# A change to a kernel

A Trainium2 kernel in raw Bass. Each change is traced through the code before it is run; then its result is given, and at the end why.

## The inputs

From the reference program:

~~~python
D_MODEL = 1024
BATCH = 1
SEQ = 256
DEPTH = 2
D_MIX = 2 * D_MODEL
SSD_WIDTH = D_MIX // 2
SSD_HEAD_DIM = 64
SSD_HEADS = SSD_WIDTH // SSD_HEAD_DIM
SSD_GROUPS = 2
SSD_STATE = 64
SSD_CONV = 4
SSD_CHUNK = 128
D_XBC = SSD_WIDTH + 2 * SSD_GROUPS * SSD_STATE
D_SSD_IN = SSD_WIDTH + D_XBC + SSD_HEADS
MLSTM_WIDTH = D_MIX // 4
MLSTM_HEAD_DIM = 128
MLSTM_HEADS = MLSTM_WIDTH // MLSTM_HEAD_DIM
MLSTM_CONV = 4
MLSTM_CHUNK = 128
D_MLSTM_IN = 2 * MLSTM_WIDTH + 2 * MLSTM_HEADS
RWKV_WIDTH = D_MIX // 4
RWKV_HEAD_DIM = 64
RWKV_HEADS = RWKV_WIDTH // RWKV_HEAD_DIM
RWKV_DECAY_RANK = 64
RWKV_AAA_RANK = 64
RWKV_GATE_RANK = 128
D_RWKV_IN = 3 * RWKV_WIDTH + RWKV_DECAY_RANK + RWKV_AAA_RANK + RWKV_GATE_RANK
D_IN = D_SSD_IN + D_MLSTM_IN + D_RWKV_IN
D_FF = 2816
FFN_HALF = 0.5
EPS = 1e-6
RWKV_GN_EPS = 64e-5
_first_inputs = first_inputs
_narrow_inputs = first_inputs
CTX_LEN = 256
GRID_W = 64
N_MIXERS = 2
FFN_DIM = 2816
N_FOURIER_GROUPS = 4
RET_HEADS = 4
N_MOD = 9
def setup_inputs(seed=0):
    out = dict(first_inputs(seed))
    for name, value in second_inputs(seed + 1).items():
        if name != "x":
            out[name + "_2"] = value
    return out
def setup_inputs(seed=0):
    import zlib
    import numpy as np
    out = dict(_drawn_inputs(seed))
    spreads = {}
    factors = {'ctx_2': 7.327,
     'c_ctx_2': 6.366,
     'ada_b_2': 8.0,
     'norm_g_2': 8.0,
     'final_g_2': 7.871,
     'four_b_2': 64.0,
     'ret_decay_2': 7.111}
    for name, (base, spread) in spreads.items():
        noise = np.random.default_rng([zlib.crc32(name.encode()), seed]).standard_normal(out[name].shape)
        drawn = base * np.exp(spread * noise) if base else spread * noise
        out[name] = jnp.asarray(drawn.astype(out[name].dtype))
    for name, factor in factors.items():
        out[name] = (out[name] * factor).astype(out[name].dtype)
    return out
~~~

## The kernel

This version passes the check below. Parts that the changes do not touch are left out, as marked.

~~~python
from contextlib import ExitStack
import numpy as np
import concourse.bass as bass
from concourse import mybir
F32 = mybir.dt.float32
F32R = mybir.dt.float32r
ALU = mybir.AluOpType
ACT = mybir.ActivationFunctionType
AX = mybir.AxisListType.X
P = 128
DECAY = float(np.exp(-0.5))
COLS1 = [("n1", 8), ("nm", 8), ("n2", 8), ("cw", 56), ("cb", 14), ("sn", 8), ("mn", 4), ("mu", 14),
         ("w0", 4), ("a0", 4), ("kk", 4), ("ka", 4), ("rk", 4), ("lw", 4), ("lb", 4)]
NCOL1 = sum(n for _, n in COLS1)
NCOLS = 2 * NCOL1 + 2 * 24 + 2 * 72 + 32
MASKS = ["ident", "tri", "ones", "negT", "neg", "bones", "l2", "l2t", "l4", "l8", "l16", "l32", "l64", "i2"]
RAW = 8
# ... lines 18 to 23 stand in the diff
        self.sem, self.n, self.at, self.counting = sem, 0, {}, True
class Part:
    def __init__(self, line, who):
        self.line, self.who = line, who
    def mark(self, *key):
        line = self.line
        line.n += 1
        if line.counting:
            line.at[(self.who, *key)] = line.at[(self.who, "end")] = line.n
        return line.sem, 1
    def __getitem__(self, key):
        key = (self.who, *key) if isinstance(key, tuple) else (self.who, key)
        return self.line.sem, self.line.at.get(key, 1) if self.line.counting else self.line.at[key]
    def ran(self):
        return (self.who, "end") in self.line.at
class Loads:
    def __init__(self, sem, count=1):
        self.sem, self.all = sem, (sem, 16 * count)
    def mark(self):
        return self.sem, 16
class Counting:
    def matmul(self, *a, **k):
        return self
    transpose = activation = tensor_tensor = tensor_scalar = scalar_tensor_tensor = tensor_copy = matmul
    tensor_reduce = reciprocal = memset = tensor_tensor_scan = dma_start = then_inc = matmul
class Engine:
    def __init__(self, eng, chained):
        self.eng, self.chained, self.seen, self.before = eng or Counting(), chained, {}, None
        self.counting = eng is None
    def wait_ge(self, sem, n):
        if n > self.seen.get(sem.name, 0):
            self.seen[sem.name] = n
            if not self.counting:
                self.eng.wait_ge(sem, n)
    def __call__(self):
        if self.chained and self.before:
            self.wait_ge(*self.before)
        return self.eng
    def mark(self, part, *key):
        inc = part.mark(*key)
        self.before = part.line.sem, part.line.n
        return inc
def mm(p, o, l, r, start=True, stop=True):
    return p().matmul(o, l, r, start=start, stop=stop, skip_group_check=True)
def mm3(p, o, wh, wl, xh, xl, start, stop):
    mm(p, o, wh, xh, start, False)
    mm(p, o, wh, xl, False, False)
    return mm(p, o, wl, xh, False, stop)
def bc(a, n):
    return a.unsqueeze(1).broadcast_to([a.shape[0], n, a.shape[1]])
def bl(a, n):
    return a.unsqueeze(2).broadcast_to([a.shape[0], a.shape[1], n])
def v256(b):
    return b[:, :].rearrange("p (a b) -> p a b", b=256)
def v128(b):
    return b[:, :].rearrange("p (a b) -> p a b", b=128)
def v64(b):
    return b[:, :].rearrange("p (a b) -> p a b", b=64)
def half(c):
    return slice((c % 2) * 256, (c % 2) * 256 + 256)
class Map:
    def __init__(self, nc, at, over=""):
        self.nc, self.at, self.name = nc, at, over
    def take(self, name, *shape, dt=F32):
        t = self.nc.alloc_sbuf_tensor_at(self.name + name, [P, *shape], dt, offset=self.at)
        self.at += (4 * int(np.prod(shape)) + 31) // 32 * 32
        assert self.at <= END
        return t[tuple(ALL for _ in range(len(shape) + 1))]
    def over(self, name):
        return Map(self.nc, self.at, self.name + name)
    def split(self, name, *shape):
        return self.take(name + "_h", *shape, dt=F32R), self.take(name + "_l", *shape, dt=F32R)
class Core:
    def __init__(self, nc, A, ctx):
        self.nc, self.A, self.ctx = nc, A, ctx
        self.lines, self.stages, self.order, self.opening = {}, {}, [], {}
        m = Map(nc, (nc.sbuf_base + LINE - 1) // LINE * LINE)
        at = [m.at + 8192 * i for i in range(5)] + [END - 8192 * (2 + i) for i in range(RAW - 5)]
        m.at = at[4] + 8192
        self.raw = [Map(nc, at[i]).take(f"raw{i}", 2048) for i in range(RAW)]
        self.far = at[3]
        self.lo = [Map(nc, at[i]).take(f"lo{i}", 2048, dt=F32R) for i in range(RAW)]
# ... lines 106 to 118 left out
        m.at = (m.at + LINE) // 256 * 256 + LINE
        self.free, self.end = m.at, END
        self.hi.append(Map(nc, m.at).take("hi2", 2048, dt=F32R))
# ... lines 122 to 132 left out
        self.xa = [self.xt[:, t, :] for t in range(2)]
# ... lines 134 to 142 left out
    def at(self, offset, name, *shape):
        return Map(self.nc, self.free + offset).take(name, *shape)
    def split(self, offset, name, *shape):
        return Map(self.nc, self.free + offset).split(name, *shape)
    def area(self, his=2):
        return Map(self.nc, self.free + (8192 if his == 3 else 0))
    def col(self, l, name, i=0, n=1):
        at = l * NCOL1
# ... lines 151 to 155 left out
    def plan(self):
# ... lines 157 to 159 left out
        for pos, name in enumerate(self.order):
# ... lines 161 to 180 left out
        for pos, name in enumerate(self.order):
            ends[name, self.phase[pos]] = pos
        first = 0
        for w, (s, n, r, width, pos) in enumerate(self.weights):
            if n == 0 and s.spare is not None:
                self.hi.append(s.spare)
                self.hislot.append((len(self.hi) - 1, None))
                self.early[next(i for i, n in enumerate(used) if n + 4 > w)].append(w)
# ... lines 189 to 200 left out
            if before is not None:
                t, _, _, _, free = self.weights[before]
                if self.phase[free] >= t.phases - t.tail:
                    free = ends[t.key, t.phases - 1]
                    if t is not s and free > first:
                        first = max(first, ends[s.key, 0])
                first = max(first, free)
                assert free < pos
                if free == first:
# ... lines 210 to 229 left out
        before = self.hislot[w][1]
# ... lines 231 to 240 left out
        for src, width, s, _, i, _, before in self.tiles:
# ... lines 242 to 252 left out
    def run(self, name, e, split=None):
        going = {}
        for pos, which in enumerate(self.order):
# ... lines 256 to 258 left out
            for w in self.early[pos] if split else ():
                split(e, w)
            next(going[which], None)
            for w in self.late[pos] if split else ():
                split(e, w)
class Stage:
    phases, his, places, since, tail, spare, his_first, near, hold = 1, 0, 0, (), 1, None, 0, 5, {}
    def __init__(self, K, kind, who, after=()):
        self.K, self.after, self.tiles, self.mine, self.last_of = K, after, {}, [], {}
# ... lines 268 to 283 left out
class Setup(Stage):
# ... lines 285 to 290 left out
        K, A = self.K, self.K.A
# ... lines 292 to 301 left out
        K, A = self.K, self.K.A
# ... lines 303 to 311 left out
    def vector(self, v):
        v().memset(self.K.st[:, 500:501], -0.5).then_inc(*v.mark(self.dv, "half"))
# ... lines 314 to 317 left out
    def gpsimd(self, g):
        g.wait_ge(*self.dv["half"])
# ... lines 320 to 334 left out
        K = self.K
# ... lines 336 to 350 left out
class Norm(Stage):
    idle = None
    def __init__(self, K, who, before, rows, hs, xs, o, scale, bias=None, mod=None, turn=None):
        super().__init__(K, "norm", who)
        self.before, self.rows, self.hs, self.scale, self.bias, self.mod = before, rows, hs, scale, bias, mod
        self.xs, self.o = xs, o
# ... lines 357 to 363 left out
        at = 2 * (j % 4) if len(self.rows) == 2 else 2 + 2 * (j % 3)
# ... lines 365 to 371 left out
    def tensor(self, p):
        K = self.K
# ... lines 374 to 379 left out
        p.wait_ge(*self.dv["xs", self.turn[-1]])
        for j, pair in enumerate(self.pairs):
            for m, (c, s) in enumerate(pair):
# ... lines 383 to 385 left out
                for t in range(2):
                    p.wait_ge(*(self.dv if c < 4 else self.ac)["xs", 2 * s + t])
                    x = p().transpose(b[:, t * 128:(t + 1) * 128], self.xs[:, 2 * s + t, c * 128:(c + 1) * 128], K.ident)
                x.then_inc(*p.mark(self.pe, "tr", j, m))
        yield
    def scalar(self, a):
        halves = [slice(0, 512), slice(512, 1024)]
        for i, t in enumerate(self.turn):
            for h, c in enumerate(halves):
                for s in self.before:
                    s.row(a, t, h)
                a().activation(self.xs[:, t, c], self.rows[t][:, c], ACT.Square, scale=1.0 / 32,
# ... lines 398 to 404 left out
        for j, pair in enumerate(self.pairs):
# ... lines 406 to 416 left out
            a().activation(self.hs[0][self.part(j)], self.out(j), ACT.Copy).then_inc(*a.mark(self.ac, "hi", j))
        yield
    def scaled_act(self, a, t):
        a.wait_ge(*self.po["r", t])
        a().activation(self.xs[:, t, 512:1024], self.rows[t][:, 512:1024], ACT.Copy,
                       scale=self.r[:, t:t + 1]).then_inc(*a.mark(self.ac, "xs", t))
    def scaled_dve(self, v, t):
        v.wait_ge(*self.po["r", t])
        v().tensor_scalar(self.xs[:, t, 0:512], self.rows[t][:, 0:512], self.r[:, t:t + 1], None,
                          ALU.mult).then_inc(*v.mark(self.dv, "xs", t))
    def vector(self, v):
        for i, t in enumerate(self.turn):
# ... lines 429 to 437 left out
        for j, pair in enumerate(self.pairs):
# ... lines 439 to 451 left out
        K, at = self.K, 8 * (3 * j + 1)
# ... lines 453 to 455 left out
    def low(self, v, j):
        v.wait_ge(*self.ac["hi", j])
        v().tensor_tensor(self.hs[1][self.part(j)], self.out(j), self.hs[0][self.part(j)].bitcast(F32),
# ... lines 459 to 474 left out
        K = self.K
# ... lines 476 to 490 left out
        K = self.K
# ... lines 492 to 511 left out
class Gated:
    def __init__(self, gates, rows, rot):
        self.gates, self.rows, self.rot = gates, rows, rot
    def vector(self, v, s, k, t, h, bank):
        c = slice(h * 512, (h + 1) * 512)
        o = self.rot[:, h, :]
        self.gates.done(v)
        v().tensor_tensor(o, bank[:, :], self.gates.gb[:, t // 2, c], ALU.mult).then_inc(*v.mark(s.dv, "out", k, t, h))
# ... lines 520 to 523 left out
class Half:
    gates = None
# ... lines 526 to 536 left out
class Ffn(Stage):
    def __init__(self, K, who, norm, finish, gu, down, parts, nt, rot, hf):
        super().__init__(K, "ffn", who)
        self.norm, self.finish, self.parts, self.nt = norm, finish, parts, nt
        self.his, self.places = (3, 8) if nt == 2 else (2, 7)
        self.rot, self.hf, self.tail, self.loads = rot, hf, nt, ()
        ph, j, n = 0, 0, 0
        self.groups, self.hold = [], {}
        for k, count in enumerate(parts):
# ... lines 546 to 565 left out
        at = 4 * (k % 2) + 2 * (j % 2)
# ... lines 567 to 573 left out
    def tensor(self, p):
        K, nt, N, hs, hf = self.K, self.nt, 128 * self.nt, self.norm.hs, self.hf
        self.enter(p)
        n, J = 0, 0
        for k, count in enumerate(self.parts):
            for j in range(count):
# ... lines 580 to 586 left out
                for h, o in enumerate(self.pair(k, J)):
                    for c in range(8):
                        if J == 0:
                            self.norm.ready(p, c)
                        x = mm3(p, o, wh[:, c, h, :], wl[:, c, h, :], hs[0][:, c, 0:N], hs[1][:, c, 0:N], c == 0, c == 7)
# ... lines 592 to 596 left out
            if k == 0 and self.finish.gates:
                p.wait_ge(*self.finish.gates.rows.ac["row"])
            for group in self.groups[k]:
# ... lines 600 to 605 left out
                for at, ((i, chunk), t) in enumerate(order):
# ... lines 607 to 612 left out
                    for h in range(2):
                        c = slice(h * 512, (h + 1) * 512)
                        x = mm3(p, self.back(k, t, h)[:, :], hf[0][:, j, rows], hf[1][:, j, rows], wh[:, c], wl[:, c],
# ... lines 616 to 627 left out
    def scalar(self, a):
        N = 128 * self.nt
# ... lines 630 to 633 left out
        for k, count in enumerate(self.parts):
            for j in range(count):
                s = self.rot[:, J % 3, :]
# ... lines 637 to 644 left out
                a().activation(self.hf[0][:, j, 0:N], s, ACT.Copy).then_inc(*a.mark(self.ac, "hi", J))
# ... lines 646 to 654 left out
    def vector(self, v):
        N = 128 * self.nt
        self.enter(v)
        J = 0
        for k, count in enumerate(self.parts):
            for j in range(count):
                s = self.rot[:, J % 3, :]
# ... lines 662 to 665 left out
                v().tensor_tensor(self.hf[1][:, j, 0:N], s, self.hf[0][:, j, 0:N].bitcast(F32),
# ... lines 667 to 678 left out
class RowNorm(Stage):
    phases = 2
    def __init__(self, K, who, before, gain, junk, src, result=None, ctx=None):
        super().__init__(K, "rows", who)
        self.before, self.gain, self.junk, self.src, self.result, self.ctx = before, gain, junk, src, result, ctx
# ... lines 684 to 692 left out
    def scalar(self, a):
        K = self.K
        for t in range(2):
            for h in range(2):
# ... lines 697 to 699 left out
                a().activation(self.junk[:, t, c], K.xa[t][:, c], ACT.Square, scale=1.0 / 32,
# ... lines 701 to 708 left out
    def vector(self, v):
        K = self.K
        v.wait_ge(*self.loaded.all)
        for t in range(2):
# ... lines 713 to 717 left out
            for h in range(2):
                c = slice(512 * h, 512 * h + 512)
                v().scalar_tensor_tensor(out=K.xa[t][:, c], in0=K.xa[t][:, c], scalar=r, in1=self.gain[:, c], op0=ALU.mult,
                                         op1=ALU.mult).then_inc(*v.mark(self.dv, "x", t, h))
            yield
    def store(self, sp):
        o = self.result.rearrange("o (t p) d -> t p (o d)", p=P)
        for t in range(2):
            for h in range(2):
                c = slice(512 * h, 512 * h + 512)
                sp.wait_ge(*self.dv["x", t, h])
                sp().dma_start(o[t][:, c], self.K.xa[t][:, c]).then_inc(*self.stored.mark())
        sp.wait_ge(*self.stored.all)
class Mixer:
    def __init__(self, K, l):
# ... lines 733 to 737 left out
        assert m.at == K.free + 10240
        self.hx = m.split(who + "hx", 8, 256)
        self.gl = m.take(who + "gl", 256)
        assert m.at == K.free + ROWS
        far = Map(K.nc, K.far)
# ... lines 743 to 746 left out
        self.ys = out.split("ys", 16, 256)
# ... lines 748 to 764 left out
        self.S = scan.take("S", 4, 4, 64)
        self.SA, self.Yb, self.Yc = (scan.take(n, 16, 64) for n in ("SA", "Yb", "Yc"))
        self.Xt = Map(K.nc, first).take(who + "Xt", 2, 1024)
        self.zt = Map(K.nc, first + 8192).take(who + "zt", 2, 1024)
        self.sw = Map(K.nc, first + 16384).take(who + "sw", 3, 4, 128)
        self.ot = Map(K.nc, first + 24576).take(who + "ot", 2, 512)
        rest = Map(K.nc, first + 28672).over(who + "rest")
# ... lines 772 to 780 left out
        xt, zt = (Map(K.nc, first + i).split(who + f"ys{i}", 4, 256) for i in (0, 8192))
# ... lines 782 to 797 left out
        self.l, self.M, self.norm = l, M, norm
# ... lines 799 to 810 left out
        A, l, small = self.K.A, self.l, self.M.small
# ... lines 812 to 816 left out
        K = self.K
# ... lines 818 to 829 left out
        K, us = self.K, self.M.us
# ... lines 831 to 841 left out
class Prep(Stage):
# ... lines 843 to 852 left out
    def tensor(self, p):
        K, M, ps = self.K, self.M, self.K.ps
        t1, A, D = M.t[1], self.ac, self.dv
# ... lines 856 to 858 left out
        for j, name in enumerate(("w", "a")):
            rows = slice(64 * j, 64 * j + 64)
            for c in range(4):
                mm(p, ps[2 * j + c // 2][:, half(c)], M.small[rows, c * 128:(c + 1) * 128],
# ... lines 863 to 872 left out
        for c in range(4):
            mm(p, ps[c // 2][:, half(c)], M.spread[0:8, c, :], M.t[2][0:8, 0, :]).then_inc(*p.mark(self.pe, "rn", c))
# ... lines 875 to 877 left out
        for c in range(4):
            mm(p, ps[2 + c // 2][:, half(c)], K.bones, M.t[3][:, c, :]).then_inc(*p.mark(self.pe, "rk", c))
        yield
        p.wait_ge(*D["kkn", 1])
        for q, name in enumerate(("v", "KR0", "abe", "k")):
# ... lines 883 to 905 left out
    def scalar(self, a):
        K, M, l, ps = self.K, self.M, self.l, self.K.ps
# ... lines 908 to 914 left out
        for c in range(4):
            a.wait_ge(*self.pe["w", c | 1])
            a().activation(M.sgw[:, c, :], ps[c // 2][:, half(c)], ACT.Sigmoid,
                           bias=K.col(l, "w0", c)).then_inc(*a.mark(self.ac, "w", c))
        yield
        for c in range(4):
            a.wait_ge(*self.pe["a", c | 1])
            a().activation(M.ab[:, c, :], ps[2 + c // 2][:, half(c)], ACT.Sigmoid,
# ... lines 923 to 943 left out
        K, M, l, ps = self.K, self.M, self.l, self.K.ps
# ... lines 945 to 1002 left out
class Inv(Stage):
# ... lines 1004 to 1007 left out
    def tensor(self, p):
        K, M, ps = self.K, self.M, self.K.ps
        E, D, A, G = self.pe, self.dv, self.ac, self.po
        self.enter(p)
        for T in range(2):
# ... lines 1013 to 1073 left out
            for i in range(2):
# ... lines 1075 to 1079 left out
                for h in range(8):
                    c, j = divmod(h, 2)
                    hs, os = slice(h * 64, (h + 1) * 64), slice(64 * j, 64 * j + 64)
                    mm(p, b[os, c * 128:c * 128 + 64], M.nT[rs, T * 8 + h, 0:64], M.bet[rs, T, hs])
                    mm(p, b[os, c * 128 + 64:c * 128 + 128], M.cht[rs, T, hs], M.vt[rs, T, hs], True, False)
                    x = mm(p, b[os, c * 128 + 64:c * 128 + 128], M.bet[rs, T, hs], M.nT[rs, T * 8 + h, 64:128],
# ... lines 1086 to 1089 left out
        K, M, ps = self.K, self.M, self.K.ps
# ... lines 1091 to 1114 left out
        K, M, ps, D = self.K, self.M, self.K.ps, self.dv
# ... lines 1116 to 1164 left out
        K, M, G = self.K, self.M, self.po
# ... lines 1166 to 1189 left out
class Scan(Stage):
# ... lines 1191 to 1196 left out
        K, M, ps, E, D = self.K, self.M, self.K.ps, self.pe, self.dv
        S = M.S
# ... lines 1199 to 1248 left out
    def scalar(self, a):
        M, l = self.M, self.l
        self.enter(a)
        for i, nm in enumerate(("mlstm_wq", "mlstm_wk", "mlstm_wv")):
# ... lines 1253 to 1281 left out
        K, M, l, ps, E, D = self.K, self.M, self.l, self.K.ps, self.pe, self.dv
        S = M.S
# ... lines 1284 to 1330 left out
        self.M, self.norm, self.prep = M, norm, prep
# ... lines 1332 to 1339 left out
        K, M, E, hx = self.K, self.M, self.pe, self.M.hx
# ... lines 1341 to 1383 left out
class RestOut(Stage):
    phases = 25
    def __init__(self, K, l, M, rest, inv):
        super().__init__(K, "rout", f"rout{l}")
# ... lines 1388 to 1390 left out
        K, M, E = self.K, self.M, self.rest.pe
# ... lines 1392 to 1426 left out
    def columns(self, c):
        return self.rest.bank(c // 2)[:, half(c)] if c < 10 else self.M.xm[:, c - 10, :]
    def vector(self, v):
        K, M, D = self.K, self.M, self.dv
# ... lines 1431 to 1452 left out
        v().tensor_scalar(M.nA, M.nA, -1.0, None, ALU.mult).then_inc(*v.mark(D, "A"))
# ... lines 1454 to 1457 left out
class Turned(Stage):
# ... lines 1459 to 1466 left out
    def turn_act(self, a, first, count, banks, name):
        for c in range(count):
            a.wait_ge(*self.pe["back", c // 2])
            a().activation(self.M.yc[first + c][0], self.K.ps[banks[c // 2]][:, half(c)], ACT.Copy,
                           scale=self.K.col(self.l, name, c)).then_inc(*a.mark(self.ac, "hi", c))
    def turn_dve(self, v, first, count, banks, name):
        for c in range(count):
            hi, lo = self.M.yc[first + c]
            v.wait_ge(*self.ac["hi", c | 1])
            v().scalar_tensor_tensor(out=lo, in0=self.K.ps[banks[c // 2]][:, half(c)], scalar=self.K.col(self.l, name, c),
                                     in1=hi.bitcast(F32), op0=ALU.mult, op1=ALU.subtract).then_inc(*v.mark(self.dv, "lo", c))
class Ssd(Turned):
# ... lines 1479 to 1488 left out
        K, M, ps, E, D, A = self.K, self.M, self.K.ps, self.pe, self.dv, self.ac
# ... lines 1490 to 1569 left out
    def scalar(self, a):
        K, M, ps, E, D, A = self.K, self.M, self.K.ps, self.pe, self.dv, self.ac
        self.enter(a)
        for n in range(4):
# ... lines 1574 to 1576 left out
            if n == 1:
                a.wait_ge(*D["en"])
                a().activation(self.wd, self.en, ACT.Exp).then_inc(*a.mark(A, "wd"))
                a().activation(self.xa1, self.acu[:, 16:32], ACT.Exp).then_inc(*a.mark(A, "xa"))
# ... lines 1581 to 1610 left out
        K, M, ps, E, D, A = self.K, self.M, self.K.ps, self.pe, self.dv, self.ac
# ... lines 1612 to 1659 left out
        K, M, T, g, q = self.K, self.M, n // 4, n // 2 % 2, n % 2
# ... lines 1661 to 1669 left out
    def add_across(self, v, g):
        M = self.M
        tmp, x = M.xw[:, g * 512:(g + 1) * 512], M.Xt[:, 1, g * 512:(g + 1) * 512]
        v.wait_ge(*self.ac["xa"])
# ... lines 1674 to 1679 left out
        K, M = self.K, self.M
# ... lines 1681 to 1697 left out
class Mlstm(Turned):
# ... lines 1699 to 1713 left out
    def tensor(self, p):
        K, M, ps, E, D, A = self.K, self.M, self.K.ps, self.pe, self.dv, self.ac
        xcc, xm, qT, kT, vt, Dm = M.xc[:, 10:14, :], M.xm, self.qT, self.kT, self.vt, self.Dm
        four = [slice(h * 128, (h + 1) * 128) for h in range(4)]
# ... lines 1718 to 1723 left out
        for T in range(2):
            for h in range(4):
                at = 4 * T + h
                mm(p, ps[4 + T][:, four[h]], M.nl[:, at:at + 1].broadcast_to([P, 128]), K.tri, True, False)
                x = mm(p, ps[4 + T][:, four[h]], M.li[:, at:at + 1].broadcast_to([P, 128]), K.ident, False, True)
# ... lines 1729 to 1740 left out
        for h in range(4):
            x = mm(p, ps[6][:, four[h]], xcc[:, h, 0:128], M.sw[:, 1, h, :])
        x.then_inc(*p.mark(E, "kt"))
        yield
        for T in range(2):
            p.wait_ge(*A["qk", 1 + T])
            for h in range(4):
                x = mm(p, ps[4 if T else 7][:, four[h]], xm[:, h, tok[T]], M.sw[:, 2, h, :])
# ... lines 1749 to 1756 left out
        for h in range(4):
            x = mm(p, ps[6][:, four[h]], M.kt[:, h, :], M.vw[:, h, :])
# ... lines 1759 to 1766 left out
        for T in range(2):
            p.wait_ge(*D["s", T])
            for h in range(4):
                x = p().transpose(ps[4 if T else 5][:, four[h]], Dm[T][:, h, :], K.ident)
# ... lines 1771 to 1776 left out
        for h in range(4):
            mm(p, ps[6][:, four[h]], qT[:, h, tok[1]], self.Cs[:, h, :])
# ... lines 1779 to 1801 left out
        K, M, ps, E, D, A = self.K, self.M, self.K.ps, self.pe, self.dv, self.ac
# ... lines 1803 to 1866 left out
        K, M, ps, E, D, A = self.K, self.M, self.K.ps, self.pe, self.dv, self.ac
# ... lines 1868 to 1948 left out
class MixOut(Stage):
# ... lines 1950 to 1954 left out
        self.which = [6, 7, 0, 1, 2, 3, 4, 5]
# ... lines 1956 to 1965 left out
    def tensor(self, p):
        K = self.K
        yield
        p.wait_ge(*self.ssd.dv["lo", 7])
        for q in range(7):
            parts = [(q + i, c) for i in range(2 if q == 6 else 1) for c in range(2)]
            order = [(a, t) for t in range(2) for a in parts] if q == 6 else [(a, t) for a in parts for t in range(2)]
            for at, ((n, c), t) in enumerate(order):
# ... lines 1974 to 2011 left out
class Out(Stage):
# ... lines 2013 to 2021 left out
    def tensor(self, p):
        K, ys = self.K, self.ys
        self.enter(p)
        yield
        for q in range(7):
            parts = [(q + i, c) for i in range(2 if q == 6 else 1) for c in range(2)]
            order = [(a, t) for t in range(2) for a in parts] if q == 6 else [(a, t) for a in parts for t in range(2)]
            for at, ((n, chunk), t) in enumerate(order):
# ... lines 2030 to 2076 left out
class Fourier(Stage):
    his, phases, places, tail = 2, 15, 7, 4
    def __init__(self, K, who, before, l, rows, finish):
        super().__init__(K, "four", who)
        self.before, self.l, self.rows, self.finish = before, l, rows, finish
        self.Z, self.fs = K.at(0, "fZ", 2, 4, 257), K.split(16384, "fs", 8, 512)
        self.wx, self.d2, self.mid = K.at(67584, "fwx", 1024), K.at(63488, "fd2", 2, 512), K.at(71680, "fmid", 256)
        self.wxs = [Map(K.nc, K.free + at).take(f"fwx{at}", 1024, dt=F32R) for at in (12288, 67584)]
        self.hT, self.rot, self.d1 = K.at(72704, "fhT", 8, 256), K.at(80896, "frot", 2, 512), K.at(84992, "fd1", 2, 257)
        self.sines, self.fx = K.at(87104, "fsin", 2, 256), K.split(98304, "fx", 512)
        self.xs = [K.at(0, "fxs0", 2, 1024), K.at(90112, "fxs", 2, 1024)]
        self.ms, self.r = K.st[:, 0:4].rearrange("p (t h) -> p t h", h=2), K.st[:, 8:10]
        self.first, self.second = Loads(K.sem("four_first")), Loads(K.sem("four_second"), 2)
        for q, t in enumerate(back_tiles(K.A["four_w_2"], 0, 8)):
# ... lines 2091 to 2100 left out
    def tensor(self, p):
        K, E = self.K, self.pe
        yield
        for s in range(2):
            for i in range(21):
# ... lines 2106 to 2111 left out
                if i < 8:
                    for t in range(2):
                        p.wait_ge(*(self.dv if i < 4 else self.ac)["xs", s, t])
                        x = p().transpose(b[:, t * 128:(t + 1) * 128], self.xs[s][:, t, i * 128:(i + 1) * 128], K.ident)
# ... lines 2116 to 2121 left out
                else:
                    g = i - 16
                    p.wait_ge(*self.second.all)
                    for h in range(2 if g < 4 else 1):
                        for m in range(2):
                            if g < 4:
                                self.emptied(p, 21 * s + 8 + 4 * m + g)
                                z, o = self.Z[:, m, g, h * 128:(h + 1) * 128], b[:, half(h)]
                            else:
                                z, o = self.Z[:, m, :, 256], b[0:4, 0:256]
                            x = mm(p, o, z, self.d2[:, m, half(h)], m == 0, m == 1)
# ... lines 2133 to 2137 left out
        for q in range(4):
            wh, wl = (w.rearrange("p (c n) -> p c n", n=1024) for w in self.ready(p, q))
            order = [(jj, t) for jj in range(2) for t in range(4)] if q < 3 else [(jj, t) for t in range(4) for jj in range(2)]
            for at, (jj, t) in enumerate(order):
# ... lines 2142 to 2159 left out
    def scalar(self, a):
        K, E, A, l = self.K, self.pe, self.ac, self.l
# ... lines 2162 to 2165 left out
        for s in range(2):
            for i in range(21):
# ... lines 2168 to 2180 left out
                elif i >= 16:
# ... lines 2182 to 2188 left out
                    if g:
                        a.wait_ge(*self.dv["e", n - 1])
                        a().activation(self.fs[0][:, 2 * g - 2:2 * g, half(s)], self.rot[:, (g - 1) % 2, :].rearrange(
                            "p (a b) -> p a b", a=2), ACT.Copy).then_inc(*a.mark(A, "hi", s, g - 1))
                    if g == 4:
                        a.wait_ge(*self.dv["e", n])
                        a().activation(self.fx[0][0:5, half(s)], self.mid[0:5, :], ACT.Copy).then_inc(*a.mark(A, "hi", s, 4))
# ... lines 2196 to 2207 left out
    def squares(self, a, s):
        for t in range(2):
            for h in range(2):
                c = slice(512 * h, 512 * h + 512)
                self.before.row(a, 2 * s + t, h)
                a().activation(self.xs[s][:, t, c], self.rows[2 * s + t][:, c], ACT.Square, scale=1.0 / 32,
                               accum_out=self.ms[:, t, h:h + 1]).then_inc(*a.mark(self.ac, "sq", s, t, h))
    def norm_act(self, a, s):
        for t in range(2):
            a.wait_ge(*self.po["r", s, t])
            a().activation(self.xs[s][:, t, 512:1024], self.rows[2 * s + t][:, 512:1024], ACT.Copy,
                           scale=self.r[:, t:t + 1]).then_inc(*a.mark(self.ac, "xs", s, t))
    def vector(self, v):
        K, E, D, l = self.K, self.pe, self.dv, self.l
# ... lines 2222 to 2226 left out
        for s in range(2):
            for i in range(21):
                n = 21 * s + i
                if self.mine_dve(n):
# ... lines 2231 to 2237 left out
                    elif i < 20:
                        g = i - 16
                        u, sines, o = self.bank(n)[:, 0:256], self.sines[:, g % 2, :], self.rot[:, g % 2, :]
# ... lines 2241 to 2245 left out
                    else:
# ... lines 2247 to 2251 left out
                        fx = (slice(0, 5), half(s))
# ... lines 2253 to 2271 left out
    def low(self, v, s, g):
        fs = (ALL, slice(2 * g, 2 * g + 2), half(s))
        v.wait_ge(*self.ac["hi", s, g])
        v().tensor_tensor(self.fs[1][fs], self.rot[:, g % 2, :].rearrange("p (a b) -> p a b", a=2),
                          self.fs[0][fs].bitcast(F32), ALU.subtract).then_inc(*v.mark(self.dv, "lo", s, g))
    def norm_dve(self, v, s):
# ... lines 2278 to 2281 left out
        for t in range(2):
            v.wait_ge(*self.po["r", s, t])
            v().tensor_scalar(self.xs[s][:, t, 0:512], self.rows[2 * s + t][:, 0:512], self.r[:, t:t + 1], None,
                              ALU.mult).then_inc(*v.mark(self.dv, "xs", s, t))
# ... lines 2286 to 2297 left out
class Ret(Stage):
# ... lines 2299 to 2301 left out
        self.norm, self.yT = norm, yT
        self.cs = K.area().take("rcs", 2, 256)
        self.far, self.which = m.take("rfar", 2, 4, 256), m.take("rwhich", 2, 2, 256)
# ... lines 2305 to 2316 left out
    def project(self, p, h, kh):
        K, hs = self.K, self.norm.hs
        wh, wl = (w.rearrange("p (k n) -> p k n", k=4) for w in self.ready(p, 6 * h + kh))
        for m in range(2):
            for k in range(4):
# ... lines 2322 to 2324 left out
                mm3(p, K.ps[0][:, m * 256:(m + 1) * 256], wh[:, k, n0:n0 + 128], wl[:, k, n0:n0 + 128],
                    hs[0][:, kk, 0:256], hs[1][:, kk, 0:256], kk == 0 and m == 0, kk == 7)
        for m in range(2):
            if h == 0:
                self.norm.ready(p, 7 if m or kh else 3)
            for k in range(4):
                n0, kk = 256 + m * 128, 4 * kh + k
                x = mm3(p, K.ps[1 + m][:, :], wh[:, k, n0:n0 + 128], wl[:, k, n0:n0 + 128], hs[0][:, kk, :],
                        hs[1][:, kk, :], kk == 0, kk == 7)
        x.then_inc(*p.mark(self.pe, "tile", 6 * h + kh))
    def halves(self, p, h, kh, first, banks):
        K, hs, D, A, n = self.K, self.norm.hs, self.dv, self.ac, 6 * h + first + kh
        wh, wl = (w.rearrange("p (k n) -> p k n", k=4) for w in self.ready(p, n))
        for t, b in enumerate(banks):
# ... lines 2339 to 2345 left out
            for k in range(4):
                kk = 4 * kh + k
                x = mm3(p, K.ps[b][:, :], hs[0][:, kk, c], hs[1][:, kk, c], wh[:, k, :], wl[:, k, :], kk == 0, kk == 7)
        x.then_inc(*p.mark(self.pe, "tile", n))
    def tensor(self, p):
        K, ps, E, D, A = self.K, self.K.ps, self.pe, self.dv, self.ac
# ... lines 2352 to 2354 left out
        for h in range(4):
# ... lines 2356 to 2360 left out
            for tj in range(4):
                keys, c = self.qr[:, 1] if tj < 2 else self.qk[:, 2], slice(tj % 2 * 128, tj % 2 * 128 + 128)
                for m in range(2):
                    x = mm(p, ps[tj // 2][:, half(tj)], keys[:, m, c], self.qr[:, 0, m, :], m == 0, m == 1)
# ... lines 2365 to 2394 left out
        K, ps, E, D, A, C = self.K, self.K.ps, self.pe, self.dv, self.ac, self.K.A
# ... lines 2396 to 2436 left out
        K, ps, E, D, A = self.K, self.K.ps, self.pe, self.dv, self.ac
# ... lines 2438 to 2458 left out
            yield
            for q in range(2):
                v.wait_ge(*E["w", h, q])
                v().tensor_tensor(self.w[:, 2 * q:2 * q + 2], v256(ps[q]), self.M[:, 2 * q:2 * q + 2],
                                  ALU.mult).then_inc(*v.mark(D, "w", h, q))
            yield
            for t in range(2):
                v.wait_ge(*E["y", h, t])
                v().tensor_copy(y[:, t, :], ps[5 + t][:, :]).then_inc(*v.mark(D, "y", h, t))
            v().tensor_reduce(self.mu, y, AX, ALU.add).then_inc(*v.mark(D, "sum", h))
            v().tensor_scalar(self.mu, self.mu, 1.0 / 512, None, ALU.mult).then_inc(*v.mark(D, "mu", h))
            for t in range(2):
                v().tensor_scalar(y[:, t, :], y[:, t, :], self.mu[:, t:t + 1], None,
                                  ALU.subtract).then_inc(*v.mark(D, "yc", h, t))
            yield
            v.wait_ge(*self.po["r", h])
            for t in range(2):
                v.wait_ge(*A["g", h, t])
                v().scalar_tensor_tensor(out=y[:, t, :], in0=y[:, t, :], scalar=self.va[:, t:t + 1], in1=self.g[:, t, :],
                                         op0=ALU.mult, op1=ALU.mult).then_inc(*v.mark(D, "yn", h, t))
            yield
            yield
    def gpsimd(self, g):
        va = self.va
        self.enter(g)
        yield
        yield
        for h in range(4):
            for _ in range(4):
                yield
            g.wait_ge(*self.ac["sq", h, 1])
            g().tensor_scalar(va, va, 1.0 / 512, 1e-6, ALU.mult, ALU.add).then_inc(*g.mark(self.po, "ms", h))
            g().tensor_tensor(va, va, self.K.st[:, 500:501].broadcast_to([P, 2]), ALU.pow).then_inc(*g.mark(self.po, "r", h))
            yield
            yield
def network(K):
    A, order, stages = K.A, K.order, K.stages
    filled, rows_of = [0], []
    def put(name, stage):
        stages[name], stage.key = stage, name
        return stage
    def run(s):
        order.append(s.key)
    def fill(n=1):
        for _ in range(n):
            if filled[0] < Ada.phases:
                filled[0] += 1
                run(K.ada)
    def fill_to(tiles):
        while filled[0] < min(4 * tiles, Ada.phases):
            fill()
    def ffn(s, gates=(), late=0):
        gates = list(gates)
        for k, count in enumerate(s.parts):
            for j in range(count):
                run(s)
                if s.nt == 4:
                    fill(4)
                elif filled[0] or j > 3:
                    fill()
                if gates and j >= late:
                    run(gates.pop(0))
            for g in s.groups[k]:
                if len(g) == 1:
                    for _ in range(s.nt if g == s.groups[k][-1] else 1):
                        run(s)
                    if s.nt == 2:
                        fill(2)
    def join(s, *norms):
        norm = norms[-1]
        for t in range(s.tail):
            run(s)
            if len(norms) > 1:
                if t:
                    run(norm)
                run(norms[0])
            elif s.tail < 4 or t:
                run(norm)
        if s.tail == 4 or len(norms) > 1:
            run(norm)
# ... lines 2539 to 2549 stand in the diff
            for _ in range(3):
                run(norm)
            run(setup)
        else:
            join(before, norm)
        if (l, which) != (1, 2):
            ffn(s)
        return s
    def mixers(l, before):
        M = Mixer(K, l)
        norm = put(f"mn{l}", Norm(K, f"mn{l}", [before], K.xa, M.hx, K.at(ROWS, f"mn{l}xs", 2, 1024),
                                  K.at(ROWS + 8192, f"mn{l}no", 3, 512), lambda c, s: K.col(l, "nm", c)))
        norm.idle = 0, 14
        prw = put(f"prw{l}", ProjRw(K, l, M, norm))
        prep = put(f"prep{l}", Prep(K, l, M, prw))
        inv = put(f"inv{l}", Inv(K, l, M, prep))
        scan = put(f"scan{l}", Scan(K, l, M, inv))
        rest = put(f"rest{l}", Rest(K, l, M, norm, prep))
        ev = put(f"rout{l}", RestOut(K, l, M, rest, inv))
        ssd = put(f"ssd{l}", Ssd(K, l, M, scan, ev))
        ml = put(f"ml{l}", Mlstm(K, l, M, scan, ev, ssd))
        out = put(f"out{l}", MixOut(K, f"out{l}", M, rest, scan, ssd, ml, A["w_out"][l], Whole(K.xa)))
        def beside(s, *counts):
            for n in counts:
                run(s)
                for i in range(n):
                    run(rest)
        def conv(n=1):
            for _ in range(n):
                run(ev)
        join(before, norm)
        for _ in range(prw.phases):
            run(prw)
        for i in range(4):
            run(rest)
        beside(prep, 0, 4, 6, 6, 2, 4, 2, 0)
        beside(inv, 1, 1)
        conv()
        beside(inv, 1, 1)
        conv()
        beside(inv, 1, 2)
        conv()
        beside(inv, 1, 2)
        conv()
        beside(inv, 1, 1)
        conv()
        beside(inv, 1, 1)
        conv()
        beside(inv, 1, 2)
        conv()
        beside(inv, 2, 1)
        conv()
        beside(inv, 1, 1)
        for i in range(2):
            beside(inv, 1)
            conv()
            beside(inv, 1)
        beside(inv, 1, 1, 1)
        conv()
        beside(inv, 2, 2)
        conv()
        beside(inv, 3)
        beside(scan, 4)
        conv()
        beside(scan, 4)
        conv(2)
        beside(scan, 6)
        conv(7)
        beside(scan, 3, 3, 4, 4)
        conv()
        for i in range(10):
            run(rest)
        beside(scan, 10)
        conv(2)
        for s in "osmsmsmsmsmsmsmsmsmsmsmsmsmsmsmsmomomomomoo":
            run({"s": ssd, "m": ml, "o": out}[s])
        return out, [ssd, ml]
# ... lines 2627 to 2633 stand in the diff
                                    lambda c, v: K.mods[:, l, 24 * j + c, v:v + 1], (l, j), turn))
        if j == 0:
            rows_of.append(put(f"grow{l}", GateRows(K, l, norm, 6)))
        gates = put(name + "g", Gates(K, name + "g", [norm], rows_of[l], j, nt // 2, gb))
        s = put(name, Ffn(K, name, norm, Gated(gates, rows, K.at(fin, name + "fin", 2, 512)), A["ffn_gu_2"][l, j // 2],
                          A["ffn_w_down_2"][l, j // 2], parts, nt, K.at(rot, name + "rot", 3, N), hf))
        if spare:
            s.spare = Map(K.nc, K.free + spare).take(name + "hi", 2048, dt=F32R)
        return norm, [rows_of[l]] * (0 if j else 2) + [gates], s
    setup = put("set", Setup(K))
    K.setup, K.ada = setup, put("ada", Ada(K, setup))
    run(setup)
    K.opening = {0: 3, 1: 4}
    ct = Map(K.nc, K.end - 8192).take("ct", 2, 1024)
    both = K.xa + [ct[:, t, :] for t in range(2)]
    s = setup
# ... lines 2650 to 2659 stand in the diff
    fill_to(36)
    join(s, rows1, norm)
    ffn(half, gates)
    gb, rot = K.at(49152, "four_gb", 2, 1024), K.at(59392, "four_fin", 2, 512)
    gates = put("fourgates", Gates(K, "fourg", [half], rows_of[0], 1, 2, gb))
    four = put("four", Fourier(K, "four", half, 0, both, Gated(gates, both, rot)))
    for s in (half, half, four, half, half, four, gates, four, four, four, four, four, four):
# ... lines 2667 to 2674 stand in the diff
    fill_to(72)
    before = half
    norm, gates, half = half_ffn(1, 0, 4, [11, 11], both, before, 45056, 61440, (0, 16384), 90112, 32768, 38912,
                                 (45056, 67584), 69632)
    norm.idle = 0, 22
    join(before, norm)
    ffn(half, gates)
    yT, hs = K.at(8192, "retyT", 16, 256), K.split(24576, "reths", 8, 512)
    m = Map(K.nc, K.free + 57344)
    norm = put("retn", Norm(K, "retn", [half], both, hs, K.at(8192, "retxs", 4, 1024), K.at(57344, "retno", 3, 512),
                            lambda c, v: K.sct[:, c, v:v + 1], lambda c, v: K.mods[:, 1, 24 + c, v:v + 1], (1, 1)))
    ret = put("ret", Ret(K, "ret", norm, yT, ct, m))
    ret.spare = K.area().take("rethi", 2048, dt=F32R)
    assert m.at <= K.end - 2 * 8192, (m.at, K.end - 2 * 8192)
    ys = K.split(24576, "ys", 16, 256)
    gb, rot = K.at(57344, "retgb", 1, 1024), K.at(63488, "retfin", 2, 512)
    gates = put("retgates", Gates(K, "retg", [ret], rows_of[1], 1, 1, gb))
    rout = put("retout", Out(K, "retout", [ret], A["ret_w_out_2"][0], yT, ys, Gated(gates, K.xa, rot), 6))
    norm.idle = 0, 22
    join(half, norm)
    for _ in range(ret.phases):
        run(ret)
    for q in range(rout.phases - rout.tail):
# ... lines 2698 to 2704 stand in the diff
    join(rout, norm)
    ffn(half, gates)
    K.final = put("rows2", RowNorm(K, "rows2", [half], K.at(83968, "fg", 1024), K.at(53248, "junk2", 2, 1024), A["final_g_2"],
                                   K.out))
    half.loads = [K.final]
    for _ in range(half.tail):
        run(half)
        run(K.final)
def build(nc, A, out):
    with ExitStack() as ctx:
        K = Core(nc, A, ctx)
        K.out = out
        network(K)
        K.plan()
        for name in ("pe", "ac", "dv", "po"):
            program(K, name, None)
        K.start_over()
        block = ctx.enter_context(nc.Block())
        @block.sync
        def _(eng):
            sp = Engine(eng, False)
            K.setup.sync(sp)
            K.fetch(sp)
            K.final.store(sp)
        @block.tensor
        def _(eng):
            program(K, "pe", eng)
        @block.scalar
        def _(eng):
            program(K, "ac", eng)
        @block.vector
        def _(eng):
            program(K, "dv", eng)
        @block.gpsimd
        def _(eng):
            program(K, "po", eng)
def program(K, name, eng):
    e = Engine(eng, name != "pe")
    K.run(name, e, {"ac": K.split_hi, "dv": K.split_lo}.get(name))
def constants():
    f = np.float32
    i = np.arange(128)
    a, b = np.meshgrid(i, i, indexing="ij")
    ch = a // 64 == b // 64
    def level(n):
        h = n // 2
        return ((a // n == b // n) & (a % n < h) & (b % n >= h)).astype(f)
    m = dict(ident=np.eye(128), tri=a <= b, ones=np.ones((128, 128)), negT=np.where(a <= b, 0, -1e30),
             neg=np.where(b <= a, 0, -1e30), bones=ch, l2=level(2).T, l2t=level(2), l4=level(4), l8=level(8),
             l16=level(16), l32=level(32), l64=level(64), i2=np.hstack([np.eye(128)[:, :64] + np.eye(128)[:, 64:]] * 2))
    c = {"c_msk": np.stack([np.asarray(m[n], f) for n in MASKS], 1)}
    strict, incl = (ch & (a < b)).astype(f), (ch & (a <= b)).astype(f)
    c["c_mask2"] = np.stack([strict, incl], 1)
    c["c_scan"] = np.broadcast_to((np.arange(256) % 64 != 0).astype(f), (128, 256)).copy()
    n = np.arange(256)
    ang = 2 * np.pi * ((n[:, None] * n[None, :]) % 256) / 256
    C, S = np.cos(ang), np.sin(ang)
    d1 = np.concatenate([C[:, :128], S[:, :128], C[:, 128:129]], 1).astype(f)
    d2 = (np.concatenate([C, S], 1) / 256).astype(f)
    c["c_dft1"] = d1.reshape(2, 128, 257).transpose(1, 0, 2).copy()
    c["c_dft2"] = d2.reshape(2, 128, 512).transpose(1, 0, 2).copy()
    inv = (f(10000.0) ** (-np.arange(64, dtype=f) / f(64))).astype(f)
    row, colm = (n // 64).astype(f), (n % 64).astype(f)
    g = np.concatenate([row[:, None] * inv, colm[:, None] * inv], 1).astype(f)
    c["c_rope"] = np.stack([np.cos(g).T, np.sin(g).T], 1).astype(f)
    dif = n[None, :] - n[:, None]
    t = np.stack([np.concatenate([np.maximum(dif, 0), 256 + dif]), np.concatenate([np.maximum(-dif, 0), 256 - dif])])
    c["c_far"] = t.astype(f).reshape(2, 4, 128, 256).transpose(2, 0, 1, 3).copy()
    t = np.stack([dif >= 0, dif <= 0]).astype(f)
    c["c_which"] = t.reshape(2, 2, 128, 256).transpose(2, 0, 1, 3).copy()
    return c
def layout(x):
    col = lambda a: np.ascontiguousarray(a).reshape(-1, 128).T
    d = {}
    def tiles(w, n):
        m = w.shape[1] // n
        return np.ascontiguousarray(w.reshape(8, 128, m, n).transpose(2, 1, 0, 3)).reshape(m, 128, 8 * n)
    def gate_up(g, u):
        w = np.stack([g.reshape(8, 128, 22, 128), u.reshape(8, 128, 22, 128)])
        return np.ascontiguousarray(w.transpose(3, 2, 1, 0, 4)).reshape(22, 128, 2048)
# ... lines 2785 to 2809 left out
    for n in ("x", "mlstm_wq", "mlstm_wk", "mlstm_wv", "rwkv_w_up", "rwkv_a_up", "rwkv_g_up", "w_out", "ctx_2",
              "final_norm", "final_g_2", "ret_w_out_2"):
# ... lines 2812 to 2840 left out
    arrays, A = {}, {}
# ... lines 2842 to 2844 left out
        A[name] = nc.dram_tensor("in_" + name, a.shape, mybir.dt.from_np(a.dtype), kind="ExternalInput").ap()
# ... lines 2846 to 2849 left out
~~~

## The check

Each version is built for the chip and then run in the instruction-level simulator with its race detector on. The run must end, and the outputs must be finite and agree with the reference within bounds. A version can fail by a data race, a semaphore race, a deadlock, NaN or inf, wrong values, a read of memory that it has not written, or a refusal by the build. The simulator fills memory that was never written with NaN and refuses most reads of bytes that still belong to an earlier tile.

## Change 1, to the kernel above

~~~diff
--- before.py
+++ after.py
@@ -18,6 +18,7 @@
 ROWS = 27648
 END = 229248
 LINE = 128
+BEGINS = {"f10": 32, "f20": 96, "f11": 160, "f21": 224, "half12": 192, "half00": 32, "half02": 224, "half10": 0}
 ALL = slice(None)
 class Line:
     def __init__(self, sem):
@@ -2539,11 +2540,11 @@
         run(norm)
     def first(l, which, before, since=()):
         name, gain = f"f{which}{l}", "n1" if which == 1 else "n2"
-        norm = put(name + "n", Norm(K, name + "n", [before], K.xa, K.split(8192, name + "hs", 8, 256),
-                                    K.at(ROWS, name + "xs", 2, 1024), K.at(ROWS + 8192, name + "no", 3, 512),
+        norm = put(name + "n", Norm(K, name + "n", [before], K.xa, K.split(8192 + BEGINS[name], name + "hs", 8, 256),
+                                    K.at(ROWS + 256, name + "xs", 2, 1024), K.at(ROWS + 8192 + 256, name + "no", 3, 512),
                                     lambda c, s: K.col(l, gain, c)))
         s = put(name, Ffn(K, name, norm, Half(K.xa), A[f"ffn{which}_w_gate_up"][l], A[f"ffn{which}_w_down"][l], [22], 2,
-                          K.at(8192 + 16384, name + "rot", 3, 256), K.split(ROWS + 16384, name + "hf", 22, 256)))
+                          K.at(8192 + 16384 + 256, name + "rot", 3, 256), K.split(ROWS + 16384, name + "hf", 22, 256)))
         s.since = since
         norm.idle = None if before is setup else (0, 15) if which == 1 else (4, 15)
         if before is setup:
@@ -2627,7 +2628,7 @@
     def half_ffn(l, j, nt, parts, rows, before, xs, o, hs, gb, rot, fin, hf, spare, turn=None):
         name, N = f"half{l}{j}", 128 * nt
         gb = K.at(gb, name + "gb", nt // 2, 1024)
-        hs = [Map(K.nc, K.free + at).take(f"{name}hs{i}", 8, N, dt=F32R) for i, at in enumerate(hs)]
+        hs = [Map(K.nc, K.free + at + BEGINS[name]).take(f"{name}hs{i}", 8, N, dt=F32R) for i, at in enumerate(hs)]
         hf = [Map(K.nc, K.free + at).take(f"{name}hf{i}", max(parts), N, dt=F32R) for i, at in enumerate(hf)]
         norm = put(name + "n", Norm(K, name + "n", [before], rows[:nt], hs, K.at(xs, name + "xs", nt, 1024),
                                     K.at(o, name + "no", 3, 512), lambda c, v: K.sct[:, c, v:v + 1],
@@ -2650,10 +2651,10 @@
     for l in range(2):
         s = first(l, 1, s)
         s = first(l, 2, *mixers(l, s))
-    rows1 = put("rows1", RowNorm(K, "rows1", [s], K.at(89088, "fn", 1024), K.at(ROWS, "junk1", 2, 1024), A["final_norm"],
+    rows1 = put("rows1", RowNorm(K, "rows1", [s], K.at(89344, "fn", 1024), K.at(ROWS, "junk1", 2, 1024), A["final_norm"],
                                  None, ct))
     s.loads = [rows1]
-    norm, gates, half = half_ffn(0, 0, 4, [11, 11], both, rows1, ROWS, ROWS + 16384, (0, 72704), 16384, 93184, 89088,
+    norm, gates, half = half_ffn(0, 0, 4, [11, 11], both, rows1, ROWS, ROWS + 16384, (0, 72704), 16640, 93440, 89344,
                                  (ROWS, 50176), 16384, [2, 3, 0, 1])
     norm.idle = 0, 30
     ffn(s, [norm, norm], late=8)
@@ -2667,8 +2668,8 @@
         run(s)
     for _ in range(3):
         run(four)
-    norm, gates, half = half_ffn(0, 2, 4, [11, 11], both, four, 0, 16384, (45056, 61440), 90112, 77824, 83968, (0, 22528),
-                                 90112)
+    norm, gates, half = half_ffn(0, 2, 4, [11, 11], both, four, 0, 16384, (45056, 61440), 90368, 78080, 84224, (0, 22528),
+                                 90368)
     norm.idle = 0, 17
     join(four, norm)
     ffn(half, gates)
@@ -2698,7 +2699,8 @@
         run(rout)
         if q < 1:
             run(gates)
-    norm, gates, half = half_ffn(1, 2, 2, [22], K.xa, rout, 8192, 16384, (53248, 61440), 69632, 79872, 75776, (8192, 30720),
+    norm, gates, half = half_ffn(1, 2, 2, [22], K.xa, rout, 8192, 16384, (53248, 61440), 69632 + 256,
+                                 79872, 75776, (8192, 30720),
                                  None)
     half.since = [ret]
     norm.idle = 0, 21
~~~

### Trace

1. The hunks, in order.
   - Hunk 1 adds `BEGINS`, byte shifts of 0 to 224 per stage name.
   - Hunk 2 (`first`): `hs` starts at 8192+BEGINS, and `xs`, `no` and `rot` move by 256. `hf` stays.
   - Hunk 3 (`half_ffn`): both `hs` halves start BEGINS later. `hf` and `spare` are not shifted there.
   - Hunk 4: `fn` moves to 89344. For half00, `gb` becomes 16640, `rot` 93440 and `fin` 89344; `hs` (0, 72704), `hf` and `spare` 16384 are textually unchanged.
   - Hunk 5 (half02): `gb` 90368, `rot` 78080, `fin` 84224, `spare` 90368.
   - Hunk 6 (half12): `gb` 69888.
   - No semaphore, PSUM bank or shape changes.

2. Are all names in `BEGINS`? `first` builds f10, f20, f11 and f21. The half calls are half00, half02, half10 and half12. All eight keys exist, and the shifts are multiples of 32, so float32r alignment holds. No KeyError.

3. Layout inside `first`, relative to K.free.
   - `hs` is 2 × 8·256·4 = 16384 bytes, ending at most at 24576+224 = 24800.
   - `rot` is [24832, 27904), from 3·256·4 = 3072 bytes.
   - `xs` is [27904, 36096), and `no` is [36096, 42240).
   - `hf` starts at 44032 and takes 45056 bytes, to 89088.
   - `hs` starts at or above 8192, past the third hi slot that `area` reserves with `his == 3`.

   Everything is disjoint within the stage.

4. Does the last `rot` slot, [26880, 27904), collide with the following mixer norm's `xs` at ROWS = 27648, or with `junk1` at the same place? Those are written by the Square after `s.row(a, t, h)` in `Norm`, that is, after a finished output row. The row needs its own down matmuls over every chunk, and those need all `hf` lo parts, the last reads of `rot`. For `junk1`, the RowNorm lines that wait are left out, but the same row is its input. The overlap is ordered through the data.

5. f20 after the mixer: `xs` moves by 256 while `MixOut` may still run token tile t=1. The mixer's own offsets for `ys` are left out, so nothing is claimed there.

6. half12, with nt=2:
   - `hs` is [53440, 61632) and [61632, 69824).
   - `gb` is [69888, 73984), `fin` is [75776, 79872), and `rot` is [79872, 82944).
   - `hf` ends at 53248, and the final gain is at 83968.

   There is no overlap among these and no spare.

7. half00, with nt=4, so each `hs` part is 8·512·4 = 16384 bytes and BEGINS is 32.
   - `hs[0]` is [32, 16416), and `hs[1]` is [72736, 89120).
   - `hf` is [27648, 50176) and [50176, 72704).
   - `fin` is [89344, 93440), `rot` is [93440, 99584), and `gb` is [16640, 24832).
   - The spare is `Map(K.nc, K.free + spare).take(name + "hi", 2048, dt=F32R)` with `spare` 16384, giving [16384, 24576).

   In the code before, `hs[0]` ended exactly at 16384. Now `hs[0]` and the spare share [16384, 16416): 32 bytes on every partition.

8. Are both alive at once? The plan says `if n == 0 and s.spare is not None: self.hi.append(s.spare)`, and the slot's predecessor is `None`. So the spare holds the high half of the stage's weight tile 0, split early by ScalarE through `split_hi`. The matmuls of J = 0 read that tile as `wh[:, c, h, :]` and `hs[0][:, c, 0:N]` in the same instructions. Both must be whole together, so the overlap is not a reuse after death.

9. Which elements? In `hs[0]`, the last 32 bytes are chunk c=7, tokens 504..511. In the spare, the first 32 bytes are the tile's first eight floats. By `gate_up`'s order (chunk, gate/up, channel), that is c=0, gate, channels 0..7.

10. Order of accesses, with tile 0's hi split first, as `early` arranges.
    - ScalarE later writes `hs[0][self.part(j)]` in `Norm.scalar`. The write that holds chunk 7 puts activations over the eight weights.
    - TensorE's first J=0 matmul, c=0, reads those weights, and of the norm's chunks it has asked only for `self.norm.ready(p, c)` with c=0. The body of `ready` is left out, but its argument is a chunk, and it is called again for each c up to 7.
    - Trip c=0 reads spare bytes [16384, 16416). Trip c=7 is the first that asks for chunk 7.

11. Does anything make the chunk 7 write wait for trip c=0, or trip c=0 wait for the write? The hi write depends on the norm's transposes, marked `"tr", j, m`. These are all issued in `Norm.tensor` before its yield, earlier than the Ffn matmuls, so they say nothing about trip c=0 having read. In the other direction, `ready` with c=0 asks for chunk 0, not 7. The Trainium skill's overview states that engines run in parallel and synchronize only through semaphores. So the ScalarE write and the TensorE read of the same 32 bytes have no visible order.

12. If the split came after the chunk 7 write instead, tile 0 would overwrite tokens 504..511. `Norm.low` on VectorE reads `hs[0]` after `ac["hi", j]`, and the spare has no predecessor to wait for, so that order would also expose unordered access. Were every access ordered by a hidden line, eight weights or eight activations would still be replaced, which gives wrong values.

13. half02:
    - `hs` is [45280, 61664) and [61664, 78048), `rot` is [78080, 84224), and `fin` is [84224, 88320).
    - `gb` and the spare are [90368, 98560).

    These are disjoint within the stage. However, Fourier's `fx` is `K.split(98304, "fx", 512)`, whose high half is [98304, 100352). The old spare ended at 98304; the new one covers `fx[0]` columns 0..63. Tile 0 of half02 is split early, and the previous stage may still need `fx`. The lines of Fourier's last matmuls are left out, so this is a second, later suspicion that stays open.

14. Weighing: the half00 overlap is certain from arithmetic and comes earlier than the Fourier one. Its bytes are live as weight and as activation in the same J=0 loop. Only the per-chunk `ready` lies between ScalarE's chunk 7 write and TensorE's chunk 0 read. The race detector should meet this before the outputs are compared. If `ready` is coarser than its argument suggests, the result is likely a refused read instead. The forecast is a data race on the 32 bytes at K.free+16384.

Verdict before the run: it fails with a data race (chance of passing: 4 in 100).

### Result

The version failed with a data race.

~~~text
RaceCondition: Single-core race (core 0)
WRITE(half00hs0_240) without proper synchronization with prior op READ(half00hi_248) which is PE instruction #9379, but this WRITE is only synchronized with PE instructions through #9377.
Prior Instruction I-11277 :  PE Matmult out=[dt.float32@ps0_set:[[512, 128], [1, 512]]] in=[dt.float32r@half00hs1_241_set:[[4096, 128], [1, 512]], dt.float32r@half00hi_248_set:[[2048, 128], [1, 128]]] start_tensor_calc=False stop_tensor_calc=False tile_size=(128, 128) tile_position=(0, 0) 
Current Instruction I-22143 : ACT Activation wait:S[s_norm_act]>=111 out=[dt.float32r@half00hs0_240_set+3584:[[4096, 128], [1, 512]]] in=[dt.float32@half00no_245_set+512:[[1536, 128], [1, 512]], 0, 1, 0] func=ActivationFunctionType.Copy  update:S[s_norm_act]++1
~~~

## Trying a fix

Steps 7 and 10 hold: ACT writes half00hs0_240 at +3584, chunk 7, over half00hi_248, which PE #9379 reads; the write is covered only through #9377. The spare must begin beyond hs[0]. Step 13's half02 spare likely repeats the slip over `fx`; its old start clears that.

~~~diff
--- before.py
+++ after.py
@@ -2656,5 +2656,5 @@
     s.loads = [rows1]
     norm, gates, half = half_ffn(0, 0, 4, [11, 11], both, rows1, ROWS, ROWS + 16384, (0, 72704), 16640, 93440, 89344,
-                                 (ROWS, 50176), 16384, [2, 3, 0, 1])
+                                 (ROWS, 50176), 16640, [2, 3, 0, 1])
     norm.idle = 0, 30
     ffn(s, [norm, norm], late=8)
@@ -2670,5 +2670,5 @@
         run(four)
     norm, gates, half = half_ffn(0, 2, 4, [11, 11], both, four, 0, 16384, (45056, 61440), 90368, 78080, 84224, (0, 22528),
-                                 90368)
+                                 90112)
     norm.idle = 0, 17
     join(four, norm)
~~~

The half00 spare becomes [16640, 24832), past `hs[0]` at 16416, on its `gb` as before, and short of f21's `rot` at 24832. The half02 spare returns to [90112, 98304), clear of `fx` and of `fin`, which ends at 88320. No count or semaphore changes. The remaining risk is the half02 `gb`, now 256 bytes off its spare, and shifted tiles in later stages that the first run never reached. Chance of passing: 85 in 100.

The patched version passed the check.

The run confirms that the patch cures the half00 overlap, in the simulator only (the patched version was not run on a chip). It adds no wait and gives up one part of the change, the shift of half02's spare. That second hunk was a guess at Fourier's left-out lines and was not tested alone, so it is not proven necessary. half02's `gb` at 90368 still reaches 256 bytes into `fx`, and the check accepts that.

## Why change 1 failed

The deciding rule, from the Trainium skill's overview, is that engines run in parallel and synchronize only through semaphores. Before the change no semaphore was needed between the chunk 7 write and the reads of tile 0: `hs[0]` began at 0 and ended exactly where the spare began. A chip can be harmed: if the write lands before chunk 0's matmuls, eight weights per partition are replaced (not run). In the simulated order, read first, the values could survive.

The trace in hindsight. Steps 7 and 9 to 11 decided it: the 32 shared bytes, and chunk 0's read against chunk 7's write. The message settles the order that the left-out body of `ready` hid.

Step 8 is false: "Both must be whole together". Among the matmuls, the shared weights serve only trip c=0 and the shared activations only trip c=7, so a proper order could let one replace the other. Step 12 is false likewise: "eight weights or eight activations would still be replaced, which gives wrong values". With ScalarE's write ordered after the first trip c=0 (h=0) and before the first trip c=7, both values are read correctly.

Step 13's overlap of the spare with `fx`, [98304, 98560), is right by arithmetic. No message names it, and no run tried the half00 cure without moving that spare, so whether it was a fault stays open. The patched version takes only the spare out of `fx`; `gb` stays at [90368, 98560).

To carry over. When a change shifts a buffer's start by even 32 bytes, recompute its end against every buffer placed by its own constant, including a spare tile that used to begin exactly where the buffer ended, and check that the accesses to any shared bytes are ordered, each write after the last use of what it replaces.
